# A change to a kernel

A Trainium2 kernel in Tile. Each change is traced through the code before it is run; then its result is given, and at the end why.

## The inputs

From the reference program:

~~~python
D_MODEL = 1024
BATCH = 1
SEQ = 256
DEPTH = 1
ATTN_HEADS = 8
ATTN_WIDTH = D_MODEL // 2
ATTN_HEAD_DIM = ATTN_WIDTH // ATTN_HEADS
MLSTM_HEADS = 4
MLSTM_WIDTH = D_MODEL - ATTN_WIDTH
MLSTM_HEAD_DIM = MLSTM_WIDTH // MLSTM_HEADS
IN_COLS = 3 * ATTN_WIDTH + 2 * MLSTM_WIDTH
CONV_WIDTH = 4
MLSTM_CHUNK = 64
MOBA_BLOCK = 256
MOBA_TOPK = 3
MOBA_QCHUNK = 32
D_FF = ((8 * D_MODEL // 3 + 127) // 128) * 128
N_MOD = 9
EPS = 1e-6
kernel_name = 'hymba_moba_mlstm_macaron_adaln'
_first_inputs = setup_inputs
_narrow_inputs = setup_inputs
~~~

The reference program's inputs, by name, type and shape:

~~~text
x: float32 [1, 256, 1024]
c: float32 [1, 1024]
w_ada: float32 [1, 1024, 9216]
b_ada: float32 [1, 9216]
ffn1_norm: float32 [1, 1024]
ffn1_w_gate: float32 [1, 1024, 2816]
ffn1_w_up: float32 [1, 1024, 2816]
ffn1_w_down: float32 [1, 2816, 1024]
mix_norm: float32 [1, 1024]
w_in: float32 [1, 1024, 2560]
conv_w: float32 [1, 4, 512]
conv_b: float32 [1, 512]
w_q_m: float32 [1, 4, 128, 128]
w_k_m: float32 [1, 4, 128, 128]
w_v_m: float32 [1, 4, 128, 128]
w_if: float32 [1, 1536, 8]
b_if: float32 [1, 8]
mlstm_norm: float32 [1, 512]
mlstm_skip: float32 [1, 512]
attn_norm: float32 [1, 512]
w_out: float32 [1, 1024, 1024]
ffn2_norm: float32 [1, 1024]
ffn2_w_gate: float32 [1, 1024, 2816]
ffn2_w_up: float32 [1, 1024, 2816]
ffn2_w_down: float32 [1, 2816, 1024]
final_norm: float32 [1024]
~~~

## The kernel

This version passes the check below.

~~~python
from contextlib import ExitStack
import numpy as np
import concourse.bass as bass
import concourse.tile as tile
from concourse import mybir
from concourse._compat import with_exitstack
from concourse.masks import make_identity
F32 = mybir.dt.float32
F32R = mybir.dt.float32r
BF16 = mybir.dt.bfloat16
AF = mybir.ActivationFunctionType
ALU = mybir.AluOpType
AX = mybir.AxisListType
P = 128
T = 256
D = 1024
ND = 8
NF = 22
W = T + 2
NH = 4
AH = 8
EPS = 1e-6
NEG = -1e30
C_BADA = 0
C_N1 = 72
C_N2 = 80
C_N3 = 88
C_NF = 96
C_CW = 104
C_CB = 120
C_MN = 124
C_SK = 128
C_AN = 132
C_BIF = 136
NSM = 137
TC = {"schedule_with_timeline_sim": True}
class Ordered:
    def __init__(self, tc, eng):
        self.tc, self.eng, self.on = tc, eng, False
    def __getattr__(self, name):
        f = getattr(self.eng, name)
        def call(*a, **k):
            r = f(*a, **k)
            return self.tc.keep_in_program_order(r) if self.on else r
        return call
@with_exitstack
def layer(ctx: ExitStack, tc: tile.TileContext, i, out: bass.AP):
    nc = tc.nc
    act, dve, pool, pe = (Ordered(tc, e) for e in (nc.scalar, nc.vector, nc.gpsimd, nc.tensor))
    sp = nc.sync
    def ordered(on):
        for e in (act, dve, pool, pe):
            e.on = on
    ordered(True)
    cst = ctx.enter_context(tc.tile_pool(name="cst", bufs=1))
    wp = ctx.enter_context(tc.tile_pool(name="wp", bufs=1))
    tmp = ctx.enter_context(tc.tile_pool(name="tmp", bufs=3))
    psp = ctx.enter_context(tc.tile_pool(name="psp", bufs=1, space=bass.MemoryType.PSUM))
    cnt = [0]
    def nm(s):
        cnt[0] += 1
        return f"{s}_{cnt[0]}"
    BANKS = {"b": 2, "m": 2, "a": 4}
    def bank(tag):
        return psp.tile([P, 512], F32, tag=tag, name=nm("ps" + tag), bufs=BANKS[tag])
    def t256(tag="t", dt=F32, bufs=2):
        return tmp.tile([P, T], dt, tag=tag, name=nm(tag), bufs=bufs)
    def as32(ap):
        return ap.bitcast(F32)
    def const(shape, dt, name):
        return cst.tile(shape, dt, tag=name, name=name)
    def dma(out, in_):
        return tc.keep_in_program_order(sp.dma_start(out, in_))
    def tables(name):
        tc.keep_in_program_order(act.preload_act_table_set(name))
    c_row = wp.tile([1, D], F32, tag="ada", name="c_row", bufs=3)
    x_sb = const([P, ND, T], F32, "x")
    sm = const([P, NSM], F32, "sm")
    dma(c_row, i["c"])
    dma(x_sb[:, 0:4], i["x"][:, 0:4])
    dma(x_sb[:, 4:8], i["x"][:, 4:8])
    dma(sm, i["small"])
    ones_m = const([P, P], F32, "ones_m")
    dve.memset(ones_m, 1.0 / D)
    eps_t = const([P, 1], F32, "eps")
    dve.memset(eps_t, EPS)
    tables("natural_log_exp_and_others")
    zeros = wp.tile([P, 512], F32, tag="prod", name="zeros", bufs=1)
    dve.memset(zeros, 0.0)
    ones_r = const([P, P], F32R, "ones_r")
    dve.tensor_scalar(ones_r, ones_m, float(D), None, ALU.mult)
    c_hl = wp.tile([P, D], F32R, tag="whi", name="c_hl", bufs=5)
    for k in range(2):
        dve.tensor_copy(c_hl[:, k * 512:(k + 1) * 512], zeros)
    c_bc = const([P, D], F32, "c_bc")
    sq = wp.tile([P, 2048], F32, tag="raw", name="sq", bufs=4).rearrange("p (d t) -> p d t", t=T)
    pw = bank("a")
    def warm(n):
        for _ in range(n):
            pe.matmul(pw[:, 0:P], ones_m, ones_m, start=True, stop=True)
    warm(9)
    act.activation(c_hl[0:1], c_row, AF.Copy)
    dve.tensor_tensor(c_hl[32:33], c_row, as32(c_hl[0:1]), ALU.subtract)
    pc = [bank("m") for _ in range(2)]
    for k in range(2):
        pe.matmul(pc[k], ones_r, c_hl[:, k * 512:(k + 1) * 512], start=True, stop=True)
    warm(2)
    act.activation(c_bc[:, 0:512], pc[0], AF.Copy)
    dve.tensor_tensor(sq[:, 0:4], x_sb[:, 0:4], x_sb[:, 0:4], ALU.mult)
    dve.tensor_tensor(sq[:, 0:2], sq[:, 0:2], sq[:, 2:4], ALU.add)
    act.activation(sq[:, 4:8], x_sb[:, 4:8], AF.Square)
    act.activation(c_bc[:, 512:1024], pc[1], AF.Copy)
    dve.tensor_tensor(sq[:, 4:6], sq[:, 4:6], sq[:, 6:8], ALU.add)
    ident = const([P, P], F32, "ident")
    make_identity(nc, ident)
    ident_b = const([P, P], BF16, "ident_b")
    make_identity(nc, ident_b)
    maskq = const([P, P], BF16, "maskq")
    pool.memset(maskq, 0.0)
    pool.affine_select(out=maskq, in_=maskq, compare_op=ALU.is_ge, fill=NEG, base=0,
                       pattern=[[-1, P]], channel_multiplier=1)
    maskt = const([P, T], F32, "maskt")
    pool.memset(maskt, 0.0)
    pool.affine_select(out=maskt, in_=maskt, compare_op=ALU.is_ge, fill=NEG, base=0,
                       pattern=[[1, T]], channel_multiplier=-1)
    ohc = const([P, NH, NH], F32, "ohc")
    pool.memset(ohc, 0.0)
    for h in range(NH):
        pool.memset(ohc[:, h, h:h + 1], 1.0)
    oh32 = const([36, NH, P], F32, "oh32")
    pool.memset(oh32, 0.0)
    for base in (0, 32):
        pool.affine_select(out=oh32, in_=oh32, compare_op=ALU.not_equal, fill=1.0, base=base,
                           pattern=[[1, NH], [0, P]], channel_multiplier=-1)
    ohr = const([36, NH, P], F32R, "ohr")
    dve.tensor_copy(ohr, oh32)
    SP = 1024
    chunks = [i["gu1"][n] for n in range(NF)]
    chunks += [i["dn1"][n] for n in range(11)]
    chunks += [i["wxm"][n] for n in range(2)]
    chunks += [i["wqk"][0], i["wqk"][1], i["wv"][0], i["wqk"][2], i["wqk"][3], i["wv"][1]]
    chunks += [i["wz"][n] for n in range(2)] + [i["wout"][n] for n in range(4)]
    chunks += [i["guA2"][n] for n in range(4)]
    chunks += [i["guB2"][n] for n in range(NF - 3)]
    chunks += [i["dn2"][n] for n in range(11)]
    raws, parts, used = [], [], [0]
    def raw_tile():
        return wp.tile([P, 2048], F32, tag="raw", name=nm("raw"), bufs=4)
    def load_to(n):
        while len(raws) <= min(n, len(chunks) - 1):
            src = chunks[len(raws)]
            n1 = src.shape[-1]
            raw = raw_tile()[:, 0:n1]
            cuts = 1 if len(raws) > 3 else 2
            for k in range(cuts):
                sl = slice(k * n1 // cuts, (k + 1) * n1 // cuts)
                dma(raw[:, sl], src[:, sl])
            raws.append(raw)
    def split_piece():
        if not parts or len(parts[-1]) * SP >= raws[len(parts) - 1].shape[-1]:
            parts.append([])
        raw, w = raws[len(parts) - 1], parts[-1]
        b = len(w) * SP
        m = min(SP, raw.shape[-1] - b)
        hi = wp.tile([P, SP], F32R, tag="whi", name=nm("whi"), bufs=5)
        lo = wp.tile([P, SP], F32R, tag="wlo", name=nm("wlo"), bufs=5)
        src = raw[:, b:b + m]
        act.activation(hi[:, 0:m], src, AF.Copy)
        dve.tensor_tensor(lo[:, 0:m], src, as32(hi[:, 0:m]), ALU.subtract)
        w.append((hi, lo))
    def split_to(n):
        n = min(n, len(chunks) - 1)
        while len(parts) <= n or len(parts[n]) * SP < raws[n].shape[-1]:
            split_piece()
    def weights(ahead=3):
        n = used[0]
        used[0] += 1
        load_to(n + ahead)
        split_to(n + 1)
        return parts[n]
    def part(w, b0, n):
        hi, lo = w[b0 // SP]
        b0 %= SP
        return hi[:, b0:b0 + n], lo[:, b0:b0 + n]
    def mm3(ps, w, b0, xh, xl, start, stop):
        hi, lo = part(w, b0, P)
        pe.matmul(ps, hi, xh, start=start, stop=False, skip_group_check=True)
        pe.matmul(ps, lo, xh, start=False, stop=False, skip_group_check=True)
        pe.matmul(ps, hi, xl, start=False, stop=stop, skip_group_check=True)
    mod = const([P, 72], F32, "mod")
    b1 = const([P, 72], F32, "b1")
    dve.tensor_scalar(b1, sm[:, 0:72], 1.0, None, ALU.add)
    gs = [const([P, ND], F32, f"gs{k}") for k in range(3)]
    sh = [const([P, ND], F32, f"sh{k}") for k in range(3)]
    gt = [const([P, ND], F32, f"gt{k}") for k in range(3)]
    NCOL = [C_N1, C_N2, C_N3]
    def ada(col, on_pool=False):
        t = wp.tile([P, D], F32, tag="ada", name=nm("ada"), bufs=3)
        dma(t, i["ada"][col])
        junk = wp.tile([P, D], BF16, tag="junk", name=nm("junk"), bufs=1)
        dve.scalar_tensor_tensor(junk, t, 1.0, c_bc, ALU.mult, ALU.mult,
                                 accum_out=mod[:, col:col + 1])
    def ada_gate_fin(k):
        s0 = 24 * k + 16
        dve.tensor_tensor(gt[k], mod[:, s0:s0 + 8], b1[:, s0:s0 + 8], ALU.add)
        if k != 1:
            dve.tensor_scalar(gt[k], gt[k], 0.5, None, ALU.mult)
    def scale_fin(k, a=0, b=ND, eng=dve):
        s0 = 24 * k + 8
        if b - a == 1:
            eng.tensor_scalar(gs[k][:, a:b], mod[:, s0 + a:s0 + b], b1[:, s0 + a:s0 + b],
                              sm[:, NCOL[k] + a:NCOL[k] + b], ALU.add, ALU.mult)
            return
        t = tmp.tile([P, ND], F32, tag="fin", name=nm("fin"), bufs=2)
        dve.tensor_tensor(t[:, a:b], mod[:, s0 + a:s0 + b], b1[:, s0 + a:s0 + b], ALU.add)
        dve.tensor_tensor(gs[k][:, a:b], t[:, a:b], sm[:, NCOL[k] + a:NCOL[k] + b], ALU.mult)
    def shift_fin(k, a=0, b=ND, eng=dve):
        s0 = 24 * k
        eng.tensor_tensor(sh[k][:, a:b], mod[:, s0 + a:s0 + b], sm[:, s0 + a:s0 + b], ALU.add)
    def ada_jobs(col, fin):
        r = [lambda on, c=c: ada(col + c, on) for c in range(8)]
        last = r[7]
        r[7] = lambda on: (last(on), fin())
        return r
    def scale_jobs(k):
        return ada_jobs(24 * k + 8, lambda: scale_fin(k))
    def shift_jobs(k):
        return ada_jobs(24 * k, lambda: shift_fin(k))
    def gate_jobs(k):
        return ada_jobs(24 * k + 16, lambda: ada_gate_fin(k))
    def newton(r0, v, shape, tag, eps=EPS):
        q = tmp.tile(shape, F32, tag="nw" + tag, name=nm("nw"), bufs=1)
        dve.scalar_tensor_tensor(q, r0, -0.5, r0, ALU.mult, ALU.mult)
        dve.scalar_tensor_tensor(q, v, eps, q, ALU.add, ALU.mult)
        dve.scalar_tensor_tensor(r0, q, 1.5, r0, ALU.add, ALU.mult)
    def rstd_of(parts, ones=None, tag="m", pre=True, mid=None):
        ps = bank(tag)[:, 0:T]
        for n, s in enumerate(parts):
            pe.matmul(ps, ones_m if ones is None else ones, s, start=(n == 0), stop=(n == len(parts) - 1))
        r = t256("rr", bufs=2)
        l = t256("rl", bufs=1)
        if pre:
            tables("natural_log_exp_and_others")
        act.activation(l, ps, AF.Ln, bias=eps_t)
        act.activation(r, l, AF.Exp, scale=-0.5)
        if mid:
            mid()
        newton(r, ps, [P, T], "x")
        return r
    hh = const([P, ND, W], F32R, "hh")
    hl = const([P, ND, W], F32R, "hl")
    def norm_whole(k, d, r):
        t = const([P, T], F32, "h_whole")
        dve.scalar_tensor_tensor(t, x_sb[:, d], gs[k][:, d:d + 1], r, ALU.mult, ALU.mult)
        act.activation(t, t, AF.Identity, bias=sh[k][:, d:d + 1])
        return t
    def norm_h(k, d, r):
        t = t256("ht", bufs=3)
        dve.scalar_tensor_tensor(t, x_sb[:, d], gs[k][:, d:d + 1], r, ALU.mult, ALU.mult)
        act.activation(hh[:, d, 0:T], t, AF.Identity, bias=sh[k][:, d:d + 1])
        dve.scalar_tensor_tensor(hl[:, d, 0:T], t, sh[k][:, d:d + 1], as32(hh[:, d, 0:T]), ALU.add, ALU.subtract)
    def pre_h(k, d):
        act.activation(hh[:, d, 0:T], x_sb[:, d], AF.Copy, scale=gs[k][:, d:d + 1])
        dve.scalar_tensor_tensor(hl[:, d, 0:T], x_sb[:, d], gs[k][:, d:d + 1], as32(hh[:, d, 0:T]),
                                 ALU.mult, ALU.subtract)
    def pre_shift(k):
        for c in range(2):
            act.activation(hh[:, :, T + c], sh[k], AF.Copy)
            dve.tensor_tensor(hl[:, :, T + c], sh[k], as32(hh[:, :, T + c]), ALU.subtract)
    def hilo(hi, lo, src):
        act.activation(hi, src, AF.Copy)
        dve.tensor_tensor(lo, src, as32(hi), ALU.subtract)
    acc = const([P, T], F32, "acc")
    def add_sq(d, eng):
        s = t256("sq", bufs=3)
        act.activation(s, x_sb[:, d], AF.Square)
        if d == 0:
            eng.tensor_copy(acc, s)
        elif d < ND - 1:
            eng.tensor_tensor(acc, acc, s, ALU.add)
        return s
    def residual(d, ps, g, k):
        dve.scalar_tensor_tensor(x_sb[:, d], ps, g[:, d:d + 1], x_sb[:, d], ALU.mult, ALU.add)
        if k is None:
            s = add_sq(d, pool)
            pool.tensor_scalar(fin_u[0][:, d], x_sb[:, d], sm[:, C_NF + d:C_NF + d + 1], None, ALU.mult)
            return s
        if d == ND - 1:
            s = add_sq(d, pool)
            pre_h(k, d)
        else:
            pre_h(k, d)
            s = add_sq(d, pool)
        return s
    fin_u = [None]
    def finish(gh, gl, ft, g, u):
        s = t256("sl")
        act.activation(s, g, AF.Silu)
        m = t256("gm")
        dve.tensor_tensor(m, s, u, ALU.mult)
        hilo(gh[:, ft], gl[:, ft], m)
    def finish_pre(gh, gl, ft, g, u, r):
        c = tmp.tile([P, 1], F32, tag="col", name=nm("col"), bufs=3)
        act.activation(c, g[:, T:T + 1], AF.Copy)
        t = t256("ht", bufs=3)
        dve.tensor_tensor(t, r, g[:, 0:T], ALU.mult)
        s = t256("sl")
        act.activation(s, t, AF.Silu, bias=c)
        t2 = t256("ht", bufs=3)
        dve.tensor_tensor(t2, r, u[:, 0:T], ALU.mult)
        m = t256("gm")
        dve.scalar_tensor_tensor(m, t2, u[:, T:T + 1], s, ALU.add, ALU.mult)
        hilo(gh[:, ft], gl[:, ft], m)
    ring = ["b", "m", "a", "a", "b", "m", "a", "a"]
    def ffn(k, nxt):
        nfa = 3
        with tc.tile_pool(name=f"g{k}", bufs=1) as gp:
            g2 = gp.tile([P, NF, 2, T], F32R, name=f"g2{k}")
            gh, gl = g2[:, :, 0], g2[:, :, 1]
            if k == 0:
                half = gp.tile([P, 8, 2 * T], F32, name="half")
                def adas(d):
                    ada(d, d > 0)
                    ada(8 + d)
                def fins(d):
                    scale_fin(0, d, d + 1)
                    shift_fin(0, d, d + 1)
                    norm_h(0, d, r1)
                def first(w, ps, x):
                    for ft in range(8):
                        for g in range(2):
                            pe.matmul(ps[ft][:, g * T:(g + 1) * T], w[:, (ft * 2 + g) * P:(ft * 2 + g + 1) * P], x,
                                      start=(g == 0), stop=False, skip_group_check=True)
                def outer(w, ps, d, stop, done=None):
                    for ft in range(8):
                        for g in range(2):
                            mm3(ps[ft][:, g * T:(g + 1) * T], w, (ft * 2 + g) * P, hh[:, d, 0:T], hl[:, d, 0:T],
                                start=False, stop=stop)
                        if done:
                            done(ft)
                def inner(w, f2, pb, d0, stop):
                    for d in range(4):
                        for g in range(2):
                            mm3(pb[:, g * T:(g + 1) * T], w, ((f2 * 4 + d) * 2 + g) * P, hh[:, d0 + d, 0:T],
                                hl[:, d0 + d, 0:T], start=(d == 0 and g == 0), stop=(stop and d == 3))
                def keep(ft):
                    if ft % 2:
                        act.activation(half[:, ft], ps[ft], AF.Copy)
                    else:
                        dve.tensor_copy(half[:, ft], ps[ft])
                ps = [bank(t) for t in ring]
                r1 = rstd_of([sq[:, d] for d in (0, 1, 4, 5)], pre=False,
                             mid=lambda: (warm(16), ada(8), ada(0), load_to(0), scale_fin(0, 0, 1, pool),
                                         shift_fin(0, 0, 1, pool)))
                h0 = norm_whole(0, 0, r1)
                parts.append([raws[0][:, k * SP:(k + 1) * SP] for k in range(2)])
                used[0] += 1
                for d in range(4):
                    ordered(d == 0)
                    if d < 3:
                        adas(d + 1)
                        load_to(d + 1)
                        fins(d + 1)
                        split_to(d + 1)
                        w = parts[d]
                        used[0] += d > 0
                    else:
                        w = weights()
                    if d == 0:
                        first(raws[0], ps, h0)
                    else:
                        outer(w, ps, d, False, keep if d == 3 else None)
                    if d == 1:
                        hilo(hh[:, 0, 0:T], hl[:, 0, 0:T], h0)
                ps = [bank(t) for t in ring]
                for j in range(4):
                    w = weights()
                    adas(4 + j)
                    fins(4 + j)
                    for f2 in range(2):
                        inner(w, f2, ps[2 * j + f2], 0, False)
                for d in range(4, 8):
                    w = weights()
                    if d > 5:
                        side(1, 0)
                    outer(w, ps, d, d == 7)
                late = [lambda ft=ft, pb=pb: finish(gh, gl, 8 + ft, pb[:, 0:T], pb[:, T:2 * T])
                        for ft, pb in enumerate(ps)]
                for j in range(4):
                    late.pop(0)()
                    late.pop(0)()
                    w = weights()
                    side(1, 1)
                    for f2 in range(2):
                        ft = 2 * j + f2
                        pb = bank(ring[ft])
                        inner(w, f2, pb, 4, True)
                        o = half[:, ft]
                        dve.tensor_tensor(o, o, pb, ALU.add)
                        finish(gh, gl, ft, o[:, 0:T], o[:, T:2 * T])
                late = []
                nfa = 16
            else:
                ps = [bank(t) for t in ("b", "b", "a", "a", "a", "a")]
                for d in range(ND):
                    if d % 2 == 0:
                        w = weights()
                    for n in range(6):
                        mm3(ps[n][:, 0:W], w, (d % 2 * 6 + n) * P, hh[:, d], hl[:, d],
                            start=(d == 0), stop=(d == ND - 1))
                    if d == 3:
                        r = rstd_of([acc, nxt_sq[0]])
                late = [lambda ft=ft: finish_pre(gh, gl, ft, ps[2 * ft], ps[2 * ft + 1], r) for ft in range(3)]
            for ft in range(nfa, NF):
                if late:
                    late.pop(0)()
                w = weights()
                if late:
                    late.pop(0)()
                side(*QF[k])
                if k == 0:
                    pb = bank(ring[ft % 8])
                    for d in range(ND):
                        for g in range(2):
                            mm3(pb[:, g * T:(g + 1) * T], w, (d * 2 + g) * P, hh[:, d, 0:T], hl[:, d, 0:T],
                                start=(d == 0 and g == 0), stop=(d == ND - 1))
                    finish(gh, gl, ft, pb[:, 0:T], pb[:, T:2 * T])
                else:
                    pb = [bank("maba"[ft % 4 - 3]) for g in range(2)]
                    for g in range(2):
                        for d in range(ND):
                            mm3(pb[g][:, 0:W], w, (g * ND + d) * P, hh[:, d], hl[:, d],
                                start=(d == 0), stop=(d == ND - 1))
                    finish_pre(gh, gl, ft, pb[0], pb[1], r)
            tables("natural_log_exp_and_others")
            w, rest = None, []
            for d in range(ND):
                pd = bank(ring[d % 8])
                for ft in range(NF):
                    b = d * NF + ft
                    if b % 16 == 0:
                        w = weights()
                        side(*QD[k][b // 16 % 2])
                    hi, lo = part(w, (b % 16) * P, P)
                    pe.matmul(pd, hi, g2[:, ft], start=(ft == 0), stop=(ft == NF - 1), skip_group_check=True)
                    rest.append(lambda lo=lo, ft=ft, pd=pd: pe.matmul(
                        pd[:, 0:T], lo, gh[:, ft], start=False, stop=(ft == NF - 1), skip_group_check=True))
                    while rest and (ft < NF - 4 or ft == NF - 1):
                        rest.pop(0)()
                dve.scalar_tensor_tensor(x_sb[:, d], pd[:, T:2 * T], gt[k][:, d:d + 1], x_sb[:, d], ALU.mult, ALU.add)
                nxt_sq[0] = residual(d, pd[:, 0:T], gt[k], nxt)
                if d == 6 and nxt is not None:
                    pre_shift(nxt)
    nxt_sq = [None]
    QF, QD, jobs = ((1,), (), (0,)), (((1,), (1, 0)), ((), ()), ((), ())), []
    def side(*on):
        for o in on:
            if jobs:
                jobs.pop(0)(o)
    jobs += scale_jobs(1) + gate_jobs(0) + shift_jobs(1) + gate_jobs(1) + scale_jobs(2) + shift_jobs(2)
    ffn(0, 1)
    px = [bank("a") for _ in range(4)]
    for c in range(2):
        w = weights()
        side(1)
        for d4 in range(4):
            d = c * 4 + d4
            for h in range(NH):
                mm3(px[h][:, 0:W], w, d4 * 512 + h * P, hh[:, d], hl[:, d], start=(d == 0), stop=(d == 7))
            if d == 0:
                r = rstd_of([acc, nxt_sq[0]], pre=False)
    with tc.tile_pool(name="mix", bufs=1) as mp:
        mixer(tc, nc, i, mp, locals())
    with tc.tile_pool(name="fin", bufs=1) as fp:
        u = fin_u[0] = fp.tile([P, ND, T], F32, name="u_out")
        jobs += gate_jobs(2)
        ffn(2, None)
        r = rstd_of([acc, nxt_sq[0]], pre=False)
        r2 = r.unsqueeze(1).to_broadcast([P, 2, T])
        for d in range(0, ND, 2):
            dve.tensor_tensor(u[:, d:d + 2], u[:, d:d + 2], r2, ALU.mult)
            (sp, nc.scalar)[d // 2 % 2].dma_start(out[:, d:d + 2], u[:, d:d + 2])
def mixer(tc, nc, i, mp, L):
    act, dve, pool, pe, sp = L["act"], L["dve"], L["pool"], L["pe"], L["sp"]
    nm, bank, t256, as32, dma = L["nm"], L["bank"], L["t256"], L["as32"], L["dma"]
    weights, part, mm3, hilo = L["weights"], L["part"], L["mm3"], L["hilo"]
    sm, hh, hl, tmp, eps_t = L["sm"], L["hh"], L["hl"], L["tmp"], L["eps_t"]
    residual, newton, rstd_of, tables = L["residual"], L["newton"], L["rstd_of"], L["tables"]
    ident, ident_b, maskq, maskt, ohc, ohr = (L[k] for k in ("ident", "ident_b", "maskq", "maskt", "ohc", "ohr"))
    nxt_sq, r, px, acc2 = L["nxt_sq"], L["r"], L["px"], L["acc"]
    side, jobs = L["side"], L["jobs"]
    def mt(shape, name, dt=F32, tag=None, bufs=1):
        return mp.tile(shape, dt, name=nm(name), tag=tag or name, bufs=bufs)
    def tiles(*done):
        w = weights()
        for g in range(2):
            pb = bank("b")
            for d in range(8):
                mm3(pb[:, 0:W], w, (g * 8 + d) * P, hh[:, d], hl[:, d], start=(d == 0), stop=(d == 7))
            done[g](pb)
            yield
    def shifted(dst):
        def done(pb):
            col = tmp.tile([P, 1], F32, tag="col", name=nm("col"), bufs=3)
            act.activation(col, pb[:, T:T + 1], AF.Copy)
            t = t256("ht", bufs=3)
            dve.tensor_tensor(t, r, pb[:, 0:T], ALU.mult)
            act.activation(dst, t, AF.Identity, bias=col)
        return done
    ones_h = mt([P, P], "ones_h")
    pool.memset(ones_h, 2.0 / D)
    wTv = L["raw_tile"]()
    dma(wTv, i["wm"])
    wT = wTv[:, 0:1536].rearrange("p (n e) -> p n e", e=P)
    wv0 = wTv[:, 1536:2048].rearrange("p (n e) -> p n e", e=P)
    wif = tmp.tile([P, 12, 40], F32, tag="wif", name="wif", bufs=1)
    dma(wif, i["wif"])
    wfold = mt([P, 1344], "wfold", tag="cn")
    wg = wfold[:, 0:320].rearrange("p (n c) -> p n c", c=40)
    wqk = wfold[:, 320:832].rearrange("p (n c) -> p n c", c=P)
    wv = wfold[:, 832:1344].rearrange("p (n c) -> p n c", c=P)
    def fold():
        pg = bank("a")
        for h in range(NH):
            pe.matmul(pg[:, h * 40:(h + 1) * 40], wT[:, h], wif[:, h * 3], start=(h == 0), stop=False,
                      skip_group_check=True)
            pe.matmul(pg[:, h * 40:(h + 1) * 40], wT[:, 4 + h], wif[:, h * 3 + 1], start=False, stop=True,
                      skip_group_check=True)
            pe.matmul(pg[:, 160 + h * 40:160 + (h + 1) * 40], wT[:, 8 + h], wif[:, h * 3 + 2], start=False,
                      stop=True, skip_group_check=True)
        act.activation(wfold[:, 0:320], pg[:, 0:320], AF.Copy)
        pqk = bank("a")
        for h in range(NH):
            pe.matmul(pqk[:, h * P:(h + 1) * P], wT[:, h], wT[:, 4 + h], start=(h == 0), stop=(h == NH - 1),
                      skip_group_check=True)
        act.activation(wfold[:, 320:832], pqk, AF.Copy, scale=float(P) ** -0.5)
        vmean = mt([P, NH], "vmean")
        dve.tensor_reduce(vmean, wv0, AX.X, ALU.add)
        dve.tensor_scalar(vmean, vmean, 1.0 / P, None, ALU.mult)
        for h in range(NH):
            dve.tensor_scalar(wv[:, h], wv0[:, h], vmean[:, h:h + 1], None, ALU.subtract)
    xm = mt([P, NH, T + 3], "xm", tag="A")
    dve.memset(xm[:, :, 0:3], 0.0)
    xc = mt([P, NH, T], "xc")
    def conv(h):
        col = tmp.tile([P, 1], F32, tag="col", name=nm("col"), bufs=3)
        act.activation(col, px[h][:, T:T + 1], AF.Copy)
        t = t256("ht", bufs=3)
        dve.tensor_tensor(t, r, px[h][:, 0:T], ALU.mult)
        act.activation(xm[:, h, 3:T + 3], t, AF.Identity, bias=col)
        cv = t256("gm")
        cw = C_CW + h * 4
        pool.tensor_scalar(cv, xm[:, h, 0:T], sm[:, cw:cw + 1], sm[:, C_CB + h:C_CB + h + 1], ALU.mult, ALU.add)
        for k in range(1, 4):
            dve.scalar_tensor_tensor(cv, xm[:, h, k:k + T], sm[:, cw + k:cw + k + 1], cv, ALU.mult, ALU.add)
        act.activation(xc[:, h], cv, AF.Silu)
    vm = mt([P, 2, NH, P], "vm")
    def m_values():
        for s in range(2):
            pv = bank("m")
            for h in range(NH):
                pe.matmul(pv[:, h * P:(h + 1) * P], xm[:, h, 3 + s * P:3 + (s + 1) * P], wv[:, h],
                          start=(h == 0), stop=(h == NH - 1), skip_group_check=True)
            act.activation(vm[:, s], pv, AF.Copy)
    qk = mt([P, NH, T], "qk")
    def m_queries():
        for h2 in range(2):
            pq = bank("m")
            for h in (2 * h2, 2 * h2 + 1):
                pe.matmul(pq[:, h % 2 * T:(h % 2 + 1) * T], wqk[:, h], xc[:, h], start=(h % 2 == 0), stop=True,
                          skip_group_check=True)
            act.activation(qk[:, 2 * h2:2 * h2 + 2], pq, AF.Copy)
    rows = mt([36, T], "rows", F32R)
    dve.tensor_scalar(rows, maskt[0:36], 0.0, None, ALU.mult)
    def spread(src):
        act.activation(rows[0:4], src, AF.Copy)
        dve.tensor_tensor(rows[32:36], src, as32(rows[0:4]), ALU.subtract)
    st = {}
    lneps = mt([NH, 1], "lneps")
    pool.memset(lneps, float(np.log(EPS)))
    def gates():
        pgt = bank("m")
        for h in range(NH):
            pe.matmul(pgt[0:40, 0:T], wg[:, 4 + h], xm[:, h, 3:T + 3], start=(h == 0), stop=False,
                      skip_group_check=True)
            pe.matmul(pgt[0:40, 0:T], wg[:, h], xc[:, h], start=False, stop=(h == NH - 1), skip_group_check=True)
        bi, bf = sm[0:4, C_BIF:C_BIF + 1], sm[32:36, C_BIF:C_BIF + 1]
        ee = mt([NH, T], "ee", tag="R2")
        act.activation(ee, pgt[32:36, 0:T], AF.Abs, bias=bf)
        tables("natural_log_exp_and_others")
        act.activation(ee, ee, AF.Exp, scale=-1.0)
        gf = mt([NH, T], "gf", tag="R1")
        dve.tensor_scalar(gf, pgt[32:36, 0:T], bf, 0.0, ALU.add, ALU.min)
        lg = mt([NH, T], "lg", tag="R4")
        act.activation(lg, ee, AF.Ln, bias=1.0)
        u1 = mt([NH, T], "u1", tag="R3")
        dve.tensor_scalar(u1, ee, 1.0, -1.0, ALU.add, ALU.add)
        dve.tensor_tensor(u1, u1, ee, ALU.subtract)
        dve.tensor_tensor(gf, gf, u1, ALU.add)
        dve.tensor_tensor(gf, gf, lg, ALU.subtract)
        F = mt([NH, T], "F", tag="R2")
        dve.tensor_tensor_scan(F, gf, gf, 0.0, ALU.add, ALU.bypass)
        na = st["na"] = mt([NH, T], "na", tag="R3")
        dve.scalar_tensor_tensor(na, F, bi, pgt[0:4, 0:T], ALU.subtract, ALU.subtract)
        nM = mt([NH, T], "nM", tag="R4")
        dve.tensor_tensor_scan(nM, na, na, 0.0, ALU.min, ALU.bypass)
        spread(nM)
        em = st["em"] = mt([NH, T], "em", tag="R1")
        dve.tensor_tensor(em, nM, F, ALU.subtract)
        act.activation(em, em, AF.Exp, scale=2.0, bias=lneps)
        dve.tensor_scalar(em, em, 1e-30, 1e30, ALU.max, ALU.min)
    nac = mt([P, 8], "nac")
    wE = [mt([P, 384], f"wE{h}") for h in range(NH)]
    def decays():
        na = st["na"]
        pa = bank("m")
        for s in range(2):
            pe.matmul(pa[:, s * 4:s * 4 + 4], na[:, s * P:(s + 1) * P], ident[0:4, 0:4], start=(s == 0),
                      stop=(s == 1), skip_group_check=True)
        dve.tensor_copy(nac, pa[:, 0:8])
        for h2 in range(2):
            pM = bank("m")
            for h in (2 * h2, 2 * h2 + 1):
                pe.matmul(pM[:, h % 2 * T:(h % 2 + 1) * T], ohr[:, h], rows, start=(h % 2 == 0), stop=True,
                          skip_group_check=True)
            for h in (2 * h2, 2 * h2 + 1):
                for s in range(2):
                    n = T - s * P
                    dve.scalar_tensor_tensor(wE[h][:, s * T:s * T + n],
                                             pM[:, h % 2 * T + s * P:(h % 2 + 1) * T],
                                             nac[:, s * 4 + h:s * 4 + h + 1], maskt[:, 0:n], ALU.subtract, ALU.min)
                act.activation(wE[h], wE[h], AF.Exp)
    cn = mt([P, NH, T], "cn")
    def m_scores(h):
        pS = bank("m")
        pe.matmul(pS[:, 0:T], xc[:, h, 0:P], qk[:, h], start=True, stop=False, skip_group_check=True)
        pe.matmul(pS[:, T:384], xc[:, h, P:T], qk[:, h, P:T], start=False, stop=True, skip_group_check=True)
        dve.tensor_tensor(wE[h], wE[h], pS[:, 0:384], ALU.mult)
    def m_sums(h):
        if h == 0:
            st["prow"] = bank("a")
        prow = st["prow"]
        pn = bank("b" if h == 3 else "m")
        pe.matmul(pn[:, 0:T], vm[:, 0, h], wE[h][:, 0:T], start=True, stop=False, skip_group_check=True)
        pe.matmul(pn[:, P:T], vm[:, 1, h], wE[h][:, T:384], start=False, stop=True, skip_group_check=True)
        pe.matmul(prow[0:4, 0:T], ohc[:, h], wE[h][:, 0:T], start=(h == 0), stop=False, skip_group_check=True)
        pe.matmul(prow[0:4, P:T], ohc[:, h], wE[h][:, T:384], start=False, stop=(h == NH - 1),
                  skip_group_check=True)
        act.activation(cn[:, h], pn[:, 0:T], AF.Copy)
        s = st["sq", h] = t256("sq", bufs=3)
        act.activation(s, cn[:, h], AF.Square)
    def m_vars(h):
        pe.matmul(st["prow"][0:4, T:2 * T], ohc[:, h], st["sq", h], start=False, stop=(h == NH - 1),
                  skip_group_check=True)
    def m_factors():
        prow, em = st["prow"], st["em"]
        dd = mt([NH, T], "dd", tag="R2")
        act.activation(dd, prow[0:4, 0:T], AF.Square, scale=EPS ** 0.5)
        dve.tensor_tensor(dd, dd, em, ALU.max)
        vv = mt([NH, T], "vv", tag="R3")
        dve.scalar_tensor_tensor(vv, prow[0:4, T:2 * T], 1.0 / P, dd, ALU.mult, ALU.add)
        rs = mt([NH, T], "rs", tag="R1")
        act.activation(rs, vv, AF.Ln)
        act.activation(rs, rs, AF.Exp, scale=-0.5)
        newton(rs, vv, [NH, T], "r", 0.0)
        spread(rs)
    mix0 = [mt([P, T], name, F32R) for name in ("mix0h", "mix0l")]
    def mix(k):
        return mix0 if k == 0 else (hh[:, k, 0:T], hl[:, k, 0:T])
    zs = mt([P, NH, T], "zs")
    def z_silu(h2):
        z2 = zs[:, 2 * h2:2 * h2 + 2]
        tc.keep_in_program_order(act.activation(z2, z2, AF.Silu))
    def m_out_pre(h):
        dve.scalar_tensor_tensor(cn[:, h], cn[:, h], sm[:, C_MN + h:C_MN + h + 1], zs[:, h], ALU.mult, ALU.mult)
        pool.tensor_tensor(xc[:, h], xc[:, h], zs[:, h], ALU.mult)
    def m_spread():
        st["pb"] = [bank("b") for _ in range(2)]
        for h in range(NH):
            pe.matmul(st["pb"][h // 2][:, h % 2 * T:(h % 2 + 1) * T], ohr[:, h], rows, start=(h % 2 == 0), stop=True,
                      skip_group_check=True)
    def m_out(h):
        t1 = t256("ht", bufs=3)
        dve.tensor_tensor(t1, cn[:, h], st["pb"][h // 2][:, h % 2 * T:(h % 2 + 1) * T], ALU.mult)
        dve.tensor_tensor(t1, t1, xc[:, h], ALU.add)
        hilo(*mix(4 + h), t1)
    sc = 64 ** -0.5
    va = mt([P, 2, 512], "va")
    oa = mt([P, 4, T + 3], "oa", tag="A")
    def queries(j):
        qa, ka = st["qk", j] = mt([P, T], "qa", bufs=2), mt([P, T], "ka", bufs=2)
        return tiles(shifted(qa), shifted(ka))
    def scores(j):
        qa, ka = st["qk", j]
        ps = [bank("a"), bank("a")]
        for e in range(2):
            rw = slice(e * 64, e * 64 + 64)
            pe.matmul(ps[e][:, 0:P], qa[rw, 0:P], ka[rw, 0:P], start=True, stop=False,
                      skip_group_check=True)
            pe.matmul(ps[e][:, P:384], qa[rw, P:T], ka[rw], start=False, stop=False,
                      skip_group_check=True)
        for e in range(2):
            pe.matmul(ps[e][:, 0:P], ident_b, maskq, start=False, stop=True, skip_group_check=True)
            pe.matmul(ps[e][:, T:384], ident_b, maskq, start=False, stop=True, skip_group_check=True)
        mx = tmp.tile([P, 4], F32, tag="mx", name=nm("mx"), bufs=2)
        for e in range(2):
            dve.tensor_reduce(mx[:, e:e + 1], ps[e][:, 0:P], AX.X, ALU.max, negate=True)
            dve.tensor_reduce(mx[:, 2 + e:3 + e], ps[e][:, P:384], AX.X, ALU.max, negate=True)
        dve.tensor_scalar(mx, mx, sc, None, ALU.mult)
        pr = st["pr", j] = mt([P, 2, 384], "pr", bufs=2)
        su = tmp.tile([P, 4], F32, tag="su", name=nm("su"), bufs=2)
        ri = tmp.tile([P, 4], F32, tag="ri", name=nm("ri"), bufs=2)
        for e in range(2):
            act.activation(pr[:, e, 0:P], ps[e][:, 0:P], AF.Exp, bias=mx[:, e:e + 1], scale=sc,
                           accum_out=su[:, e:e + 1])
            act.activation(pr[:, e, P:384], ps[e][:, P:384], AF.Exp, bias=mx[:, 2 + e:3 + e], scale=sc,
                           accum_out=su[:, 2 + e:3 + e])
        dve.reciprocal(ri, su)
        for e in range(2):
            dve.tensor_scalar(pr[:, e, 0:P], pr[:, e, 0:P], ri[:, e:e + 1], None, ALU.mult)
            dve.tensor_scalar(pr[:, e, P:384], pr[:, e, P:384], ri[:, 2 + e:3 + e], None, ALU.mult)
    def values(c):
        v = [t256("gm"), t256("gm")]
        yield from tiles(shifted(v[0]), shifted(v[1]))
        pt = bank("a")
        for s in range(2):
            for g in range(2):
                pe.transpose(pt[:, (s * 2 + g) * P:(s * 2 + g + 1) * P], v[g][:, s * P:(s + 1) * P], ident)
        act.activation(va[:, :, c * T:(c + 1) * T], pt.rearrange("p (s c) -> p s c", s=2), AF.Copy)
        yield
    def turn(j):
        for e in range(2):
            pt = bank("a")
            for b in range(3):
                pe.transpose(pt[:, b * P:(b + 1) * P], st["pr", j][:, e, b * P:(b + 1) * P], ident)
            pT = st["pT", j, e] = mt([P, 384], "pT", tag=f"pT{e}", bufs=2)
            act.activation(pT, pt[:, 0:384], AF.Copy)
    def weigh(j):
        po = bank("a")
        for e in range(2):
            pT = st["pT", j, e]
            rw = slice(e * 64, e * 64 + 64)
            vs = slice(j * P + e * 64, j * P + e * 64 + 64)
            pe.matmul(po[rw, 0:T], va[:, 0, vs], pT[:, 0:T], start=True, stop=False, skip_group_check=True)
            pe.matmul(po[rw, P:T], va[:, 1, vs], pT[:, T:384], start=False, stop=True, skip_group_check=True)
        act.activation(oa[:, j, 0:T], po[:, 0:T], AF.Copy)
        s = st["osq"] = t256("sq", bufs=3)
        act.activation(s, oa[:, j, 0:T], AF.Square)
        if j == 0:
            pool.tensor_copy(acc2, s)
        elif j < 3:
            pool.tensor_tensor(acc2, acc2, s, ALU.add)
    def a_out():
        r2 = rstd_of([acc2, st["osq"]], ones_h, "a", pre=False)
        for j in range(4):
            o = oa[:, j, 0:T]
            dve.scalar_tensor_tensor(o, o, sm[:, C_AN + j:C_AN + j + 1], r2, ALU.mult, ALU.mult)
            if j == 0:
                hilo(*mix(0), o)
    side(1, 0)
    g = queries(0)
    conv(0)
    next(g)
    conv(1)
    next(g)
    fold()
    side(1, 0)
    g = queries(1)
    conv(2)
    next(g)
    conv(3)
    next(g)
    g0 = values(0)
    side(0, 1)
    next(g0)
    gates()
    next(g0)
    scores(0)
    m_queries()
    g = queries(2)
    side(0, 1)
    next(g)
    next(g0)
    m_values()
    decays()
    next(g)
    scores(1)
    turn(0)
    g = queries(3)
    side(0, 1)
    next(g)
    weigh(0)
    m_scores(0)
    m_scores(1)
    next(g)
    turn(1)
    scores(2)
    m_scores(2)
    g0 = values(1)
    side(0, 1)
    next(g0)
    weigh(1)
    scores(3)
    m_sums(0)
    next(g0)
    turn(2)
    m_scores(3)
    m_sums(1)
    g = tiles(shifted(zs[:, 0]), shifted(zs[:, 1]))
    side(1)
    next(g)
    next(g0)
    turn(3)
    weigh(2)
    for e in (pe, act, dve):
        e.on = True
    weigh(3)
    m_sums(2)
    m_vars(0)
    a_out()
    next(g)
    act.on = dve.on = False
    m_sums(3)
    m_vars(1)
    m_vars(2)
    for h in range(NH):
        act.activation(xc[:, h], xc[:, h], AF.Copy, scale=sm[:, C_SK + h:C_SK + h + 1])
    g = tiles(shifted(zs[:, 2]), shifted(zs[:, 3]))
    side(1)
    next(g)
    m_vars(3)
    m_factors()
    z_silu(0)
    next(g)
    z_silu(1)
    for h in range(NH):
        m_out_pre(h)
    for j in range(1, 4):
        hilo(*mix(j), oa[:, j, 0:T])
    po = [bank(t) for t in ("m", "m", "a", "a")]
    for c in range(4):
        w = weights()
        pe.on = c < 2
        for k2 in range(2):
            k = c * 2 + k2
            for d in range(8):
                mm3(po[d // 2][:, (d % 2) * T:(d % 2 + 1) * T], w, (k2 * 8 + d) * P, *mix(k),
                    start=(c == 0 and k2 == 0 and d % 2 == 0), stop=(c == 3 and k2 == 1))
                if (k, d) == (2, 7):
                    m_spread()
                    for h in range(NH):
                        m_out(h)
    side(*[0] * len(jobs))
    L["pre_shift"](2)
    for d in range(8):
        nxt_sq[0] = residual(d, po[d // 2][:, (d % 2) * T:(d % 2 + 1) * T], L["gt"][1], 2)
def _pack(a):
    f = np.float32
    def c(x):
        return np.ascontiguousarray(x)
    def cols(v):
        return v.reshape(-1, P).T
    r = {}
    r["x"] = c(a["x"][0].T.reshape(ND, P, T).transpose(1, 0, 2))
    r["c"] = c(a["c"].reshape(1, D))
    r["ada"] = c(a["w_ada"][0].T.reshape(72, P, D))
    sm = np.zeros((P, NSM), f)
    sm[:, 0:72] = cols(a["b_ada"][0])
    sm[:, C_N1:C_N1 + 8] = cols(a["ffn1_norm"][0])
    sm[:, C_N2:C_N2 + 8] = cols(a["mix_norm"][0])
    sm[:, C_N3:C_N3 + 8] = cols(a["ffn2_norm"][0])
    sm[:, C_NF:C_NF + 8] = cols(a["final_norm"])
    sm[:, C_CW:C_CW + 16] = a["conv_w"][0].reshape(4, NH, P).transpose(2, 1, 0).reshape(P, 16)
    sm[:, C_CB:C_CB + 4] = cols(a["conv_b"][0])
    sm[:, C_MN:C_MN + 4] = cols(a["mlstm_norm"][0])
    sm[:, C_SK:C_SK + 4] = cols(a["mlstm_skip"][0])
    sm[:, C_AN:C_AN + 4] = cols(a["attn_norm"][0])
    sm[0:4, C_BIF] = a["b_if"][0][0:4]
    sm[32:36, C_BIF] = a["b_if"][0][4:8]
    r["small"] = sm
    for n, k in (("1", "ffn1"), ("2", "ffn2")):
        gu = np.stack([a[f"{k}_w_gate"][0], a[f"{k}_w_up"][0]])
        gu = gu.reshape(2, ND, P, NF, P).transpose(2, 1, 3, 0, 4)
        whole = gu.transpose(2, 0, 1, 3, 4).reshape(NF, P, 2048)
        if n == "1":
            def outer(d, f):
                return [gu[:, k, f:f + 8].reshape(P, 2048) for k in range(d, d + 4)]
            def inner(d, f):
                return [gu[:, d:d + 4, k:k + 2].transpose(0, 2, 1, 3, 4).reshape(P, 2048) for k in range(f, f + 8, 2)]
            r["gu1"] = c(np.stack(outer(0, 0) + inner(0, 8) + outer(4, 8) + inner(4, 0) + list(whole[16:])))
        else:
            r["guA2"] = c(gu[:, :, 0:3].reshape(P, 4, 2, 768).transpose(1, 0, 2, 3).reshape(4, P, 1536))
            r["guB2"] = c(whole.reshape(NF, P, ND, 2, P)[3:].transpose(0, 1, 3, 2, 4).reshape(NF - 3, P, 2048))
        dn = a[f"{k}_w_down"][0].reshape(NF, P, ND, P).transpose(2, 0, 1, 3)
        r["dn" + n] = c(dn.reshape(11, 16, P, P).transpose(0, 2, 1, 3).reshape(11, P, 2048))
    wi = a["w_in"][0].reshape(ND, P, 20, P)
    def kouter(w):
        return c(w.reshape(2, 4, P, 512).transpose(0, 2, 1, 3).reshape(2, P, 2048))
    def columns(*tiles):
        return [wi[:, :, [k, l]].transpose(1, 2, 0, 3).reshape(P, 2048) for k, l in tiles]
    r["wqk"] = c(np.stack(columns((0, 4), (1, 5), (2, 6), (3, 7))))
    r["wv"] = c(np.stack(columns((8, 9), (10, 11))))
    r["wxm"] = kouter(wi[:, :, 12:16])
    r["wz"] = c(np.stack(columns((16, 17), (18, 19))))
    r["wout"] = c(a["w_out"][0].reshape(4, 2, P, D).transpose(0, 2, 1, 3).reshape(4, P, 2048))
    q, k, v = a["w_q_m"][0], a["w_k_m"][0], a["w_v_m"][0]
    wm = np.concatenate([q.transpose(0, 2, 1), k.transpose(0, 2, 1), v.transpose(0, 2, 1)])
    r["wm"] = c(np.concatenate([wm, v]).transpose(1, 0, 2).reshape(P, 2048))
    wif = np.zeros((P, 12, 40), f)
    w = a["w_if"][0].reshape(12, P, 8).transpose(1, 0, 2)
    wif[:, :, 0:4] = w[:, :, 0:4]
    wif[:, :, 32:36] = w[:, :, 4:8]
    r["wif"] = wif
    return r
def kernel(**inputs):
    import concourse.bacc as bacc
    from concourse.bass_utils import run_bass_kernel_spmd
    arrays = _pack({k: np.asarray(v) for k, v in inputs.items()})
    nc = bacc.Bacc("TRN2", target_bir_lowering=False, num_devices=1)
    ins = {k: nc.dram_tensor("in_" + k, v.shape, mybir.dt.from_np(v.dtype), kind="ExternalInput").ap()
           for k, v in arrays.items()}
    out = nc.dram_tensor("out", (P, ND, T), F32, kind="ExternalOutput").ap()
    with tile.TileContext(nc, **TC) as tc:
        layer(tc, ins, out)
    r = run_bass_kernel_spmd(nc, [{"in_" + k: v for k, v in arrays.items()}], core_ids=[0])
    o = r.results[0]["out"]
    return np.ascontiguousarray(o.transpose(2, 1, 0).reshape(1, T, D))
~~~

## The check

Each version is built for the chip and then run in the instruction-level simulator with its race detector on. The run must end, and the outputs must be finite and agree with the reference within bounds. A version can fail by a data race, a semaphore race, a deadlock, NaN or inf, wrong values, a read of memory that it has not written, or a refusal by the build. The simulator fills memory that was never written with NaN and refuses most reads of bytes that still belong to an earlier tile. Tile gives a tile its slot at its first write; tiles of one tag take their slots in the order in which the code first writes them, while other ready work may be reordered; a deadlock over slots is found when the kernel is built.

## Change 1, to the kernel above

~~~diff
--- before.py
+++ after.py
@@ -105,11 +105,13 @@
     for k in range(2):
         pe.matmul(pc[k], ones_r, c_hl[:, k * 512:(k + 1) * 512], start=True, stop=True)
     warm(2)
-    act.activation(c_bc[:, 0:512], pc[0], AF.Copy)
+    for k in range(2):
+        act.activation(c_bc[:, k * 512:(k + 1) * 512], pc[k], AF.Copy)
     dve.tensor_tensor(sq[:, 0:4], x_sb[:, 0:4], x_sb[:, 0:4], ALU.mult)
     dve.tensor_tensor(sq[:, 0:2], sq[:, 0:2], sq[:, 2:4], ALU.add)
     act.activation(sq[:, 4:8], x_sb[:, 4:8], AF.Square)
-    act.activation(c_bc[:, 512:1024], pc[1], AF.Copy)
+    b1 = const([P, 72], F32, "b1")
+    dve.tensor_scalar(b1, sm[:, 0:72], 1.0, None, ALU.add)
     dve.tensor_tensor(sq[:, 4:6], sq[:, 4:6], sq[:, 6:8], ALU.add)
     ident = const([P, P], F32, "ident")
     make_identity(nc, ident)
@@ -133,7 +135,6 @@
         pool.affine_select(out=oh32, in_=oh32, compare_op=ALU.not_equal, fill=1.0, base=base,
                            pattern=[[1, NH], [0, P]], channel_multiplier=-1)
     ohr = const([36, NH, P], F32R, "ohr")
-    dve.tensor_copy(ohr, oh32)
     SP = 1024
     chunks = [i["gu1"][n] for n in range(NF)]
     chunks += [i["dn1"][n] for n in range(11)]
@@ -188,8 +189,6 @@
         pe.matmul(ps, lo, xh, start=False, stop=False, skip_group_check=True)
         pe.matmul(ps, hi, xl, start=False, stop=stop, skip_group_check=True)
     mod = const([P, 72], F32, "mod")
-    b1 = const([P, 72], F32, "b1")
-    dve.tensor_scalar(b1, sm[:, 0:72], 1.0, None, ALU.add)
     gs = [const([P, ND], F32, f"gs{k}") for k in range(3)]
     sh = [const([P, ND], F32, f"sh{k}") for k in range(3)]
     gt = [const([P, ND], F32, f"gt{k}") for k in range(3)]
@@ -285,7 +284,11 @@
             s = add_sq(d, pool)
             pool.tensor_scalar(fin_u[0][:, d], x_sb[:, d], sm[:, C_NF + d:C_NF + d + 1], None, ALU.mult)
             return s
-        if d == ND - 1:
+        if k == 1:
+            s = add_sq(d, pool)
+            for j in range(2 * d - 6, 2 * d - 4) if 3 <= d < 6 else range(d, d + 1) if d >= 6 else ():
+                pre_h(k, j)
+        elif d == ND - 1:
             s = add_sq(d, pool)
             pre_h(k, d)
         else:
@@ -356,7 +359,7 @@
                 parts.append([raws[0][:, k * SP:(k + 1) * SP] for k in range(2)])
                 used[0] += 1
                 for d in range(4):
-                    ordered(d == 0)
+                    ordered(d < 3)
                     if d < 3:
                         adas(d + 1)
                         load_to(d + 1)
@@ -372,6 +375,7 @@
                         outer(w, ps, d, False, keep if d == 3 else None)
                     if d == 1:
                         hilo(hh[:, 0, 0:T], hl[:, 0, 0:T], h0)
+                        act.activation(ohr, oh32, AF.Copy)
                 ps = [bank(t) for t in ring]
                 for j in range(4):
                     w = weights()
@@ -381,24 +385,24 @@
                         inner(w, f2, ps[2 * j + f2], 0, False)
                 for d in range(4, 8):
                     w = weights()
-                    if d > 5:
-                        side(1, 0)
+                    side(1)
                     outer(w, ps, d, d == 7)
-                late = [lambda ft=ft, pb=pb: finish(gh, gl, 8 + ft, pb[:, 0:T], pb[:, T:2 * T])
-                        for ft, pb in enumerate(ps)]
+                late = [lambda ft=ft: finish(gh, gl, 8 + ft, ps[ft][:, 0:T], ps[ft][:, T:2 * T])
+                        for ft in (2, 3, 6, 7, 0, 1, 4, 5)]
                 for j in range(4):
-                    late.pop(0)()
-                    late.pop(0)()
+                    if j < 2:
+                        late.pop(0)()
+                        late.pop(0)()
                     w = weights()
-                    side(1, 1)
+                    if j == 3:
+                        side(1)
                     for f2 in range(2):
                         ft = 2 * j + f2
-                        pb = bank(ring[ft])
+                        pb = bank("a")
                         inner(w, f2, pb, 4, True)
                         o = half[:, ft]
                         dve.tensor_tensor(o, o, pb, ALU.add)
                         finish(gh, gl, ft, o[:, 0:T], o[:, T:2 * T])
-                late = []
                 nfa = 16
             else:
                 ps = [bank(t) for t in ("b", "b", "a", "a", "a", "a")]
@@ -417,9 +421,10 @@
                 w = weights()
                 if late:
                     late.pop(0)()
-                side(*QF[k])
+                if k or ft > 16:
+                    side(*QF[k])
                 if k == 0:
-                    pb = bank(ring[ft % 8])
+                    pb = bank("aaaabm"[ft - 16])
                     for d in range(ND):
                         for g in range(2):
                             mm3(pb[:, g * T:(g + 1) * T], w, (d * 2 + g) * P, hh[:, d, 0:T], hl[:, d, 0:T],
@@ -457,12 +462,12 @@
         for o in on:
             if jobs:
                 jobs.pop(0)(o)
-    jobs += scale_jobs(1) + gate_jobs(0) + shift_jobs(1) + gate_jobs(1) + scale_jobs(2) + shift_jobs(2)
+    jobs += gate_jobs(0) + scale_jobs(1) + shift_jobs(1) + gate_jobs(1) + scale_jobs(2) + shift_jobs(2)
     ffn(0, 1)
     px = [bank("a") for _ in range(4)]
     for c in range(2):
         w = weights()
-        side(1)
+        side(1, 0)
         for d4 in range(4):
             d = c * 4 + d4
             for h in range(NH):
@@ -807,7 +812,7 @@
     m_scores(3)
     m_sums(1)
     g = tiles(shifted(zs[:, 0]), shifted(zs[:, 1]))
-    side(1)
+    side(1, 0, 0)
     next(g)
     next(g0)
     turn(3)
@@ -840,6 +845,7 @@
     po = [bank(t) for t in ("m", "m", "a", "a")]
     for c in range(4):
         w = weights()
+        side(0)
         pe.on = c < 2
         for k2 in range(2):
             k = c * 2 + k2
~~~

### Trace

1. The hunks in order.
- H1: both `c_bc` copies from `pc[0]`, `pc[1]` (tag m) are adjacent on ScalarE; `b1` and its write move up.
- H2: `dve.tensor_copy(ohr, oh32)` removed.
- H3: old `b1` lines removed.
- H4: `residual` with `k == 1` delays `pre_h(1, j)` (`hh`, `hl`, `gs[1]`, `x_sb`).
- H5: `ordered(d < 3)`.
- H6: `act.activation(ohr, oh32, AF.Copy)` at d == 1.
- H7: `side` counts, order of `late`, `bank("a")` for the second half, `late = []` removed.
- H8: `side(*QF[k])` skipped at ft 16; banks `"aaaabm"[ft - 16]`.
- H9: `gate_jobs(0)` ahead of `scale_jobs(1)`; `side(1, 0)` in the `px` loop.
- H10: `side(1, 0, 0)` in the mixer.
- H11: `side(0)` in the `po` loop.

2. H1, H3. `b1` reads `sm[:, 0:72]`, written by the earlier `dma(sm, i["small"])`. Its first reader is `scale_fin(0, 0, 1, pool)`, later in the code. Both `c_bc` halves are written before the first `ada`. The copies read their banks after the matmuls that fill them.

3. H2, H6. `ohr` is `[36, NH, P]` F32R in SBUF. ScalarE writing F32R with Copy is the same form as `hi` in `split_piece`, and both operands start at partition 0. `oh32` is written by the memset and two selects at set-up. The first reader is `decays()` in the mixer, long after d == 1. The Trainium skill page "ScalarE: Activation LUTs" says copy sits in every table set, so no table is disturbed.

4. Job count. A job list must have run in program order before its result is read. New order: jobs 1-8 gate 0, 9-16 scale 1, 17-24 shift 1, 25-32 gate 1, 33-40 scale 2, 41-48 shift 2.
- Loop d = 4..7: 4 jobs, total 4.
- j == 3: one job, total 5.
- ft 17..21 with `QF[0] = (1,)`: 5 jobs, total 10.
- Down loop: `side` fires at b = 0, 16, ..., 160, with 1 job when `b // 16` is even and 2 when odd. Totals: b0 11, b16 13, b32 14, b48 16, b64 17, b80 19, b96 20, b112 22, b128 23, b144 25, b160 26.

5. Is `gt[0]` ready? It is finished with job 8, at ft 19, and first read after d = 0 of the down loop. Ready. Is `gs[1]` ready? It is finished with job 16 at b = 48, which lies in d = 2 (b 44..65). The first `pre_h(1, j)` is now at the end of d = 3, so H4 places the first read after the write. Is `sh[1]` ready? Job 24 runs at b = 144 in d = 6 (b 132..153), and `pre_shift(1)` follows the residual of d = 6. The write comes first, with one job to spare.

6. H4 coverage. d = 3 gives j = 0, 1; d = 4 gives 2, 3; d = 5 gives 4, 5; d = 6 gives 6; d = 7 gives 7. All eight columns are written once, each with j ≤ d, so `x_sb[:, j]` already holds its residual. `s` is returned on every path. The old readers of `hh`, `hl`, the gate/up matmuls among them, are all earlier. The mixer calls `residual(..., 2)` and keeps the old branch.

7. Later jobs. The `px` loop adds 4 (total 30). The mixer adds 2 six times (32, 34, 36, 38, 40, 42), then 3 (45), then 1 (46). The `po` loop adds jobs 47, 48 at c = 0, 1, after which `if jobs` makes `side` empty. `side(*[0] * len(jobs))` is then a call without arguments. `gt[1]` (32), `gs[2]` (40) and `sh[2]` (48) all precede `pre_shift(2)` and the residuals. The list is empty when `gate_jobs(2)` is added, and `QF[2]` runs its 8 jobs from ft 3 on, since `k` is nonzero there.

8. H7 banks. `ring` gives `ps[0], ps[4]` tag b; `ps[1], ps[5]` tag m; `ps[2], ps[3], ps[6], ps[7]` all four slots of a. Does a new `bank("a")` need a slot whose reader comes later in the code?
- j = 0: `finish` of ps 2, 3, then two new a tiles take those slots.
- j = 1: `finish` of ps 6, 7, then two more a tiles.
- j = 2, 3: the a tiles of j = 0, 1 were read by `dve.tensor_tensor(o, o, pb, ALU.add)` right after their matmuls.
Every slot is freed by earlier code. The lambdas look `ps` up late, and for k == 0 it is not reassigned after the second ring, so they see the right tiles.

9. H8. Four entries remain in `late`: ps 0, 1 are popped at ft 16 and ps 4, 5 at ft 17. ft 16..19 take a, ft 20 takes b, ft 21 takes m; `ft - 16` runs 0..5 over six letters. Both b and both m slots are released by ft 17. `rstd_of` takes no m bank in between. `g2` columns: 0..7 from the j loop, 10, 11, 14, 15 early, 8, 9, 12, 13 late, 16..21 from the loop. All 22 are written before the down loop. `late` reads only PSUM, so the delay meets no overwritten input. The tags `sl` and `gm` (2 slots) are written and read inside each `finish`.

10. Accumulation. `inner` sets `start` only at d == 0, g == 0. By the Trainium skill page "PSUM — Partial Sum Buffer" that clears the written-bits of the whole bank, so g = 1 overwrites on its first matmul and then adds. The tag of the bank does not alter this.

11. H5. Can forced program order for d = 0, 1, 2 close a slot cycle? Under program order a cycle needs a first write whose slot is freed by later code.
- `raw` (4 slots): `sq` is read in `rstd_of`; raw0 at mid; raw1 at d = 0; raw2 at d = 1; raw3 at d = 2 takes the slot of `sq`. raw4..6 at d = 3 need raw0 (read by `first`), raw1, raw2 (split at d = 0, 1). All are earlier.
- `whi` (5 slots): `c_hl`, pieces 1a, 1b at d = 0, 2a, 2b at d = 1. At d = 2, 3a takes the slot of `c_hl` and 3b that of 1a, read by `outer` at d = 1. `wlo` has one user fewer.
- `ada` (3 slots): `c_row` is read at set-up, and each later tile is read by the next VectorE instruction in `ada`; `c_bc` comes from ScalarE work ahead of it.
- `ht` (3 slots): written and read in `norm_h`.
`outer` at d = 1 needs `hh[:, 1]` from `fins(1)` at d = 0. No wait points forward. At d = 3 ordering is off again.

12. DMA chain. Every `dma` stays in program order. An `ada` load waits for a slot freed by earlier code: the set-up reads of `c_row`, or a VectorE read in `ada` that needs its own load, `c_bc`, the one `junk` slot and, where ordering is on, the VectorE work ahead of it. A `raw` load n + 3 waits for the split of chunk n − 1, done in an earlier `weights()`. The moved `side` calls add no forward edge. The removed lines carried no hand-written waits; Tile derives them from the accesses. SBUF use is unchanged.

13. Weighing. No read precedes its write, no tag runs out of slots, and no operand is illegal. The riskiest new access is `pre_h(1, 0)` reading `gs[1]`, which job 16 writes only at b = 48; the range `if 3 <= d < 6` closes it. Next is `pre_shift(1)` reading `sh[1]`, closed by `side(*QD[k][b // 16 % 2])` at b = 144. The remaining risk is the scheduler's reordering of unordered work around the four a slots, which program order shows to be satisfiable. The version is expected to pass.

Verdict before the run: it passes the check (chance of passing: 88 in 100).

### Result

The version passed the check. It also gave the right result on a Trainium2 chip.

## Why change 1 passed

A near version read memory that it had not written, or went out of bounds:

~~~text
RuntimeError: Attempt to read data for sbuf tensor sh1_154 (id: 29) accessed memory that's uninitialized
~~~

From that version to this one:

~~~diff
--- before.py
+++ after.py
@@ -285,5 +285,9 @@
             pool.tensor_scalar(fin_u[0][:, d], x_sb[:, d], sm[:, C_NF + d:C_NF + d + 1], None, ALU.mult)
             return s
-        if d == ND - 1:
+        if k == 1:
+            s = add_sq(d, pool)
+            for j in range(2 * d - 6, 2 * d - 4) if 3 <= d < 6 else range(d, d + 1) if d >= 6 else ():
+                pre_h(k, j)
+        elif d == ND - 1:
             s = add_sq(d, pool)
             pre_h(k, d)
@@ -391,4 +395,6 @@
                         late.pop(0)()
                     w = weights()
+                    if j == 3:
+                        side(1)
                     for f2 in range(2):
                         ft = 2 * j + f2
@@ -416,5 +422,5 @@
                 if late:
                     late.pop(0)()
-                if k or ft > 17:
+                if k or ft > 16:
                     side(*QF[k])
                 if k == 0:
~~~

The rule comes from the code. `side` pops `jobs` in order, and `sh[1]` is written only by the last entry of `shift_jobs(1)`, job 24 behind `gate_jobs(0) + scale_jobs(1)`. That job must stand before `pre_shift(nxt)`, called at `d == 6`.

This version runs 10 jobs before the down loop: 4 for d = 4..7, 1 under `if j == 3:`, and 5 under `if k or ft > 16:`. The down loop brings the total to 23 at b = 128 and 25 at b = 144, inside d = 6 (b 132..153). So `sh[1]` is written first, with one job to spare.

The near version has no `side(1)` at j == 3 and tests `ft > 17`, so it enters the loop with 8. It reaches 23 at b = 144 and job 24 at b = 160, in d = 7. `pre_shift(1)` then reads `sh[1]` with no earlier writer, matching the message on `sh1_154`. By the count either line alone would suffice for `sh[1]` (not run).

The near version also lacks the `k == 1` branch, so `pre_h(1, 0)` reads `gs[1]` at d = 0, before job 16 at b = 80. The run stopped on `sh1` first, likely because that read waits on no residual and was scheduled early. Here `if 3 <= d < 6` delays the read past b = 48.

The trace in hindsight. Steps 4 and 5 decided it: the totals 4, 5, 10, then 16 at b = 48 and 25 at b = 144 recount correctly, as do 30, 42, 45, 46 and 48 in step 7. One sentence of step 12 is inexact; Step 13 ranked `gs[1]` above `sh[1]`; the near version's message names `sh1`, and the trace had closed both reads. Step 3 rested partly on the same ScalarE write to F32R standing in `split_piece`. Step 12 followed the `raw` slots without `wTv`, which shares the tag in the mixer: while it holds a slot, load n + 3 waits for the split of chunk n, not n − 1, and that split still stands in an earlier `weights()`. The build and the runs settle those two points, and the doubt in step 13 about the four `a` slots.

To carry over. When a change reorders a queue of deferred jobs or moves the calls that pop it, count the pops in code order up to the first reader of each result, and check that the job which finishes that result has already been issued.
